# A change to a kernel

A Trainium2 kernel in raw Bass. Each change is traced through the code before it is run; then its result is given, and at the end why.

## The inputs

From the reference program:

~~~python
D_MODEL = 1024
BATCH = 1
SEQ = 2048
DEPTH = 1
HEAD_DIM = 64
N_Q_HEADS = 8
N_KV_HEADS = 2
GROUP = N_Q_HEADS // N_KV_HEADS
ATTN_WIDTH = N_Q_HEADS * HEAD_DIM
KV_WIDTH = N_KV_HEADS * HEAD_DIM
WINDOW = 128
BLOCK = 128
ROT_DIM = HEAD_DIM // 4
ROPE_THETA = 500000.0
CONV_WIDTH = D_MODEL - ATTN_WIDTH
CONV_K = 3
MIX_WIDTH = ATTN_WIDTH + CONV_WIDTH
IN_SPLITS = [ATTN_WIDTH, KV_WIDTH, KV_WIDTH, ATTN_WIDTH,
             CONV_WIDTH, CONV_WIDTH, CONV_WIDTH, CONV_WIDTH]
IN_WIDTH = sum(IN_SPLITS)
EPS = 1e-5
kernel_name = "hybrid_swa_sink_shortconv_block"
_drawn_inputs = setup_inputs
def setup_inputs(seed: int = 0) -> dict:
    key = jax.random.key(seed)
    ks = jax.random.split(key, 8)
    f32 = jnp.float32
    x = jax.random.normal(ks[0], (BATCH, SEQ, D_MODEL), f32)
    norm_g = 1.0 + 0.02 * jax.random.normal(ks[1], (D_MODEL,), f32)
    w_in = jax.random.normal(ks[2], (D_MODEL, IN_WIDTH), f32) * D_MODEL ** -0.5
    sinks = 0.5 * jax.random.normal(ks[3], (N_Q_HEADS,), f32)
    conv_w = jax.random.normal(ks[4], (CONV_K, CONV_WIDTH), f32) * CONV_K ** -0.5
    w_out = jax.random.normal(ks[5], (MIX_WIDTH, D_MODEL), f32) * MIX_WIDTH ** -0.5
    final_g = 1.0 + 0.02 * jax.random.normal(ks[6], (D_MODEL,), f32)
    return {"x": x, "norm_g": norm_g, "w_in": w_in, "sinks": sinks,
            "conv_w": conv_w, "w_out": w_out, "final_g": final_g}
def setup_inputs(seed=0):
    import zlib
    import numpy as np
    out = dict(_drawn_inputs(seed))
    spreads = {}
    factors = {'norm_g': 3.397, 'sinks': 64.0, 'final_g': 7.503}
    for name, (base, spread) in spreads.items():
        noise = np.random.default_rng([zlib.crc32(name.encode()), seed]).standard_normal(out[name].shape)
        drawn = base * np.exp(spread * noise) if base else spread * noise
        out[name] = __import__('jax').numpy.asarray(drawn.astype(out[name].dtype))
    for name, factor in factors.items():
        out[name] = (out[name] * factor).astype(out[name].dtype)
    return out
~~~

## The kernel

This version passes the check below. Parts that the changes do not touch are left out, as marked.

~~~python
from contextlib import ExitStack
import concourse.bass as bass
from concourse import mybir
ALU = mybir.AluOpType
ACT = mybir.ActivationFunctionType
F32 = mybir.dt.float32
F32R = mybir.dt.float32r
P = 128
D_MODEL = 1024
SEQ = 2048
HEAD_DIM = 64
N_Q_HEADS = 8
N_KV_HEADS = 2
GROUP = N_Q_HEADS // N_KV_HEADS
CONV_K = 3
ROT_DIM = HEAD_DIM // 4
EPS = 1e-5
SCALE = HEAD_DIM ** -0.5
MASKED = -3.0e38
T = 512
CHUNKS = SEQ // T
BLOCKS = T // P
KT = D_MODEL // P
PAIRS = N_Q_HEADS // 2
CONVS = 4
UNITS = N_KV_HEADS * BLOCKS
COL = {"Q": 0, "K": 4, "V": 5, "A": 6, "B": 10, "C": 14, "H": 18, "G": 22}
ITEMS = [("K", 0), ("V", 0), ("Q", 0), ("Q", 1),
# ... lines 29 to 35 left out
N = len(ITEMS)
N_IN = N - KT
RING3 = [j % 3 for j in range(N - 1)] + [1]
MADE = [i for i in ITEMS if i[0] in "BA"]
MIX_TILE = {i: (i[1] if i[0] == "A" else PAIRS + i[1]) for i in MADE}
GATES = [i for i in ITEMS if i[0] in "GA"]
ROPED = [i for i in ITEMS if i[0] in "KQ"]
KQV = [i for i in ITEMS if i[0] in "KQV"]
FROM_ACT = [i for i in ITEMS if i[0] in "KVQHGA"]
V_TURN = 3
HEAD = 10
QK_SLOT = [7 + 2 * u for u in range(UNITS)]
TURN_SLOT = [s + 2 for s in QK_SLOT]
PV_SLOT = [s + 3 for s in QK_SLOT]
SQUARE_SLOT = [14 + k for k in range(KT)]
SUM_SLOT, POWER_SLOT = 23, N_IN + 2
HIGH_SLOT = [N_IN] + [N_IN + k for k in range(KT - 1)]
LOW_SLOT = [s + 1 for s in HIGH_SLOT]
R_SUM_SLOT = 2
FINISH_SLOT = [4, 5, 5, 6, 7, 7, 8, 9]
STEPS_ROPE = 4
STEPS_CONV = 6
STEPS_H = 2
def at(c, per, k):
    return c * per + k
def primed(c, per, k):
    return c * per + per + k
def wait_alone(eng, sem, value, passed):
    eng.wait_ge(sem, value)
    eng.sem_inc(passed, 1)
def before(j):
    for back in (0, 1):
        for i in range(j - 1 if not back else N - 1, -1, -1):
            if RING3[i] == RING3[j]:
                return i, back
def hybrid_layer(nc, x_t, g_in_t, w_items, sinks, taps_t, g_fin_t, rope, out_t):
    with ExitStack() as ctx:
        def sb(name, shape, dt=F32):
            return ctx.enter_context(nc.sbuf_tensor(name, shape, dt))
        def ps(name, shape):
            return ctx.enter_context(nc.psum_tensor(name, shape, F32))
        def sem(name):
            return ctx.enter_context(nc.semaphore(name))
# ... lines 79 to 84 left out
        x_next = sb("x_next", [P, KT, T])
# ... lines 86 to 99 left out
        u_tail = sb("u_tail", [P, CONVS, CONV_K - 1])
        y = sb("y", [P, T])
        th = sb("th", [P, T])
        sq = sb("sq", [P, 2, T])
        acc = sb("acc", [P, T])
        r_all = sb("r_all", [P, T])
        ones = sb("ones", [P, P])
        ident = sb("ident", [P, P])
        band = sb("band", [P, 2 * P])
        band_0 = sb("band_0", [P, 2 * P])
        g_in = sb("g_in", [P, KT])
        g_fin = sb("g_fin", [P, KT])
        taps = sb("taps", [P, CONV_K, CONVS])
        sink = sb("sink", [P, N_Q_HEADS])
        neg_sink = sb("neg_sink", [P, N_Q_HEADS])
# ... lines 115 to 117 left out
        row_sum = sb("row_sum", [P, GROUP])
        denom = sb("denom", [P, GROUP])
        inv = sb("inv", [P, GROUP])
        minus_half = sb("minus_half", [P, 1])
        ps_proj = [ps(f"ps_proj{i}", [P, T]) for i in range(3)]
        ps_s = ps("ps_s", [P, 2, T])
        ps_t = ps("ps_t", [P, 2, T])
# ... lines 125 to 127 left out
        consts_in = sem("consts_in")
# ... lines 129 to 137 left out
        p_turned = sem("p_turned")
        pv_done = sem("pv_done")
        summed = sem("summed")
        w_hi = sem("w_hi")
        copied = sem("copied")
        kq_hi = sem("kq_hi")
        v_hi = sem("v_hi")
# ... lines 145 to 149 left out
        tanh_done = sem("tanh_done")
        mix_hi_done = sem("mix_hi_done")
        xn_hi_done = sem("xn_hi_done")
        squared = sem("squared")
        w_lo = sem("w_lo")
        rope_step = sem("rope_step")
        kq_lo = sem("kq_lo")
# ... lines 157 to 163 left out
        conv_step = sem("conv_step")
        silu_done = sem("silu_done")
# ... lines 166 to 170 left out
        finished = sem("finished")
        added_up = sem("added_up")
        mean_done = sem("mean_done")
        last_finished = sem("last_finished")
        signs = sem("signs")
        consts_made = sem("consts_made")
        r_done = sem("r_done")
# ... lines 178 to 180 left out
        g_scaled = sem("g_scaled")
        y_scaled = sem("y_scaled")
        band_done = sem("band_done")
        pool_passed = sem("pool_passed")
# ... lines 185 to 196 left out
        def norm_in(c):
            return 2 * c
        def norm_fin(c):
            return 2 * c + 3
        NORMS = 2 * CHUNKS
        def by_chunk(eng, slots):
            slots(0, range(HEAD), True)
            with eng.Fori(0, CHUNKS - 1) as c:
                slots(c, range(HEAD, N), False)
                slots(c + 1, range(HEAD), False)
            slots(CHUNKS - 1, range(HEAD, N), True)
        block = ctx.enter_context(nc.Block())
        @block.sync
        def _(sp):
            def load_x_first(k):
                sp.dma_start(x_next[:, k], x_t[0, :, k]).then_inc(x_first[k], 16)
            sp.dma_start(g_in[:, :], g_in_t).then_inc(g_in_sbuf, 16)
            load_x_first(0)
            def slots(c, these, edge):
                for j in these:
                    i, back = before(j)
                    count, per = came(j)
                    sp.wait_ge(w_lo, primed(c, N, i + 1 - N * back))
                    sp.dma_start(w_raw[:, RING3[j]], w_items[j]).then_inc(w_in_sbuf[RING3[j]], 16)
                    if j == 0 and these.start == 0 and edge:
                        for k in range(1, KT):
                            load_x_first(k)
                    if j == 1:
                        sp.wait_ge(rope_step, primed(c, STEPS_ROPE * len(ROPED), 0))
                        sp.dma_start(rope_t[:, :, :], rope[:, bass.ds(c, 1)].rearrange("p o a t -> p (o a) t"))\
                            .then_inc(rope_in, 16)
            by_chunk(sp, slots)
            for n in range(KT):
                sp.wait_ge(last_finished, n + 1)
                sp.dma_start(out_t[CHUNKS - 1, :, n], h[:, n]).then_inc(stored_last, 16)
            sp.wait_ge(stored_last, 16 * KT)
        @block.gpsimd
        def _(pool):
            pool.dma_start(sink[:, :], sinks.partition_broadcast(P)).then_inc(consts_in, 16)
            pool.dma_start(g_fin[:, :], g_fin_t).then_inc(consts_in, 16)
            pool.dma_start(taps[:, :, :], taps_t).then_inc(consts_in, 16)
            pool.memset(ident[:, :], 0.0).then_inc(consts_made, 1)
            pool.memset(minus_half[:, :], -0.5).then_inc(consts_made, 1)
            pool.memset(ones[:, :], 1.0).then_inc(consts_made, 1)
            pool.memset(u_tail[:, :, :], 0.0).then_inc(consts_made, 1)
            pool.memset(band[:, :], 0.0).then_inc(consts_made, 1)
            pool.wait_ge(consts_made, 5)
            pool.affine_select(out=ident[:, :], in_=ident[:, :], compare_op=ALU.not_equal, fill=1.0,
                               base=0, pattern=[[-1, P]], channel_multiplier=1).then_inc(consts_made, 1)
            pool.affine_select(out=band[:, :], in_=band[:, :], compare_op=ALU.is_ge, fill=MASKED,
                               base=-1, pattern=[[1, 2 * P]], channel_multiplier=-1).then_inc(consts_made, 1)
            pool.wait_ge(consts_made, 7)
            pool.affine_select(out=band[:, :], in_=band[:, :], compare_op=ALU.is_ge, fill=MASKED,
                               base=P, pattern=[[-1, 2 * P]], channel_multiplier=1).then_inc(consts_made, 1)
            pool.memset(band_0[:, 0:P], MASKED).then_inc(consts_made, 1)
            pool.wait_ge(consts_made, 9)
            pool.tensor_copy(band_0[:, P:], band[:, P:]).then_inc(consts_made, 1)
            pool.sem_inc(band_done, 1)
            pool.dma_start(h[:, :, :], x_t[0]).then_inc(h_in_sbuf, 16)
            def inverse_norm(number, dst):
                wait_alone(pool, mean_done, number, pool_passed)
                pool.tensor_tensor(dst[:, :], acc[:, :], minus_half[:, :].broadcast_to([P, T]), ALU.pow)\
                    .then_inc(r_done, 1)
            def was_copied(c, j):
                wait_alone(pool, copied, primed(c, len(FROM_ACT), FROM_ACT.index(ITEMS[j]) + 1), pool_passed)
            def times_r(tile, done):
                pool.tensor_tensor(tile, tile, r_all[:, :], ALU.mult).then_inc(done, 1)
            def scale_rope(c):
                wait_alone(pool, rope_in, at(c, 16, 16), pool_passed)
                wait_alone(pool, r_done, at(c, 2, 1 if isinstance(c, int) and c == 0 else 0), pool_passed)
                pool.tensor_tensor(rope_t[:, :, :], rope_t[:, :, :],
                                   r_all[:, None, :].broadcast_to([P, 2, T]), ALU.mult)\
                    .then_inc(rope_scaled, 1)
            def scale_h(c, j):
                was_copied(c, j)
                times_r(by_r[:, :], h_scaled)
                wait_alone(pool, h_scaled, at(c, STEPS_H * CONVS, STEPS_H * ITEMS[j][1] + 1), pool_passed)
                times_r(by_r[:, :], h_scaled)
            def slots(c, these, edge):
                for s in these:
                    if s == 1:
                        if edge:
                            inverse_norm(1, r_all)
                        scale_rope(c)
                    if s >= 1:
                        kind, n = ITEMS[s - 1]
                        if kind == "V":
                            was_copied(c, s - 1)
                            times_r(kq_raw[:, 1], v_scaled)
                        elif kind == "H":
                            scale_h(c, s - 1)
                        elif kind in "GA":
                            was_copied(c, s - 1)
                            times_r(by_r[:, :], g_scaled)
                        elif kind == "C":
                            wait_alone(pool, conv_step, primed(c, STEPS_CONV * CONVS, STEPS_CONV * n + 5),
                                       pool_passed)
                            times_r(y[:, :], y_scaled)
                    if s == R_SUM_SLOT and not edge:
                        inverse_norm(norm_fin(c - 1), acc)
                    if s == HEAD and not edge:
                        wait_alone(pool, xn_lo_done, at(c, KT, KT), pool_passed)
                        pool.dma_start(x_next[:, :, :], x_t[bass.ds(c + 1, 1)].rearrange("c p k t -> p (c k) t"))\
                            .then_inc(x_in, 16)
                    if s == TURN_SLOT[BLOCKS] and not edge:
                        wait_alone(pool, max_done, at(c, UNITS * GROUP, (BLOCKS + 1) * GROUP), pool_passed)
                        pool.tensor_copy(band_0[:, 0:P], band[:, 0:P]).then_inc(band_done, 1)
                    if s == POWER_SLOT and not edge:
                        wait_alone(pool, g_scaled, at(c, len(GATES), len(GATES)), pool_passed)
                        inverse_norm(norm_in(c + 1), r_all)
                    if s == HEAD - 1 and not edge:
                        wait_alone(pool, finished, at(c, KT, 0), pool_passed)
                        pool.dma_start(out_t[bass.ds(c - 1, 1)].rearrange("c p k t -> p (c k) t"), h[:, :, :])\
                            .then_inc(stored, 16)
                        wait_alone(pool, stored, at(c, 16, 0), pool_passed)
                        pool.dma_start(h[:, :, :], x_t[bass.ds(c, 1)].rearrange("c p k t -> p (c k) t"))\
                            .then_inc(h_in_sbuf, 16)
            by_chunk(pool, slots)
            pool.wait_ge(mean_done, NORMS)
            pool.tensor_tensor(acc[:, :], acc[:, :], minus_half[:, :].broadcast_to([P, T]), ALU.pow)\
                .then_inc(r_done, 1)
            pool.wait_ge(stored, 16 * (CHUNKS - 1))
        @block.scalar
        def _(act):
            def split_w(c, j):
                count, per = came(j)
                act.wait_ge(w_in_sbuf[RING3[j]], at(c, 16 * per, 16 * count))
                act.wait_ge(proj_done, primed(c, N, j - 1))
                act.activation(w_split[:, j % 2, 0], w_raw[:, RING3[j]], ACT.Copy).then_inc(w_hi, 1)
            def square(number, k, src):
                if k >= 2:
                    act.wait_ge(added_up, (KT - 1) * (number - 1) + max(1, k - 2))
                elif not (isinstance(number, int) and number == 1):
                    act.wait_ge(added_up, (KT - 1) * (number - 1))
                act.activation(sq[:, k % 2], src[:, k], ACT.Square).then_inc(squared, 1)
            def x_high(c, k):
                act.activation(xn_hi[:, k], x_next[:, k], ACT.Copy, scale=g_in[:, k:k + 1])\
                    .then_inc(xn_hi_done, 1)
            def copy_out(c, j):
                kind, n = ITEMS[j]
                if (kind, n) not in FROM_ACT:
                    return
# ... lines 339 to 343 left out
                else:
                    dst = by_r[:, :]
                    if kind == "G":
                        act.wait_ge(conv_step, primed(c, STEPS_CONV * CONVS, STEPS_CONV * n + 2))
                    else:
                        gates = len([i for i in ITEMS[:j] if i in GATES])
                        act.wait_ge(silu_done, primed(c, len(GATES), gates))
                act.activation(dst, ps_proj[RING3[j]][:, :], ACT.Copy).then_inc(copied, 1)
            def tanh(c, j):
                act.wait_ge(g_scaled, at(c, len(GATES), GATES.index(ITEMS[j]) + 1))
                act.activation(th[:, :], by_r[:, :], ACT.Tanh, scale=0.5).then_inc(tanh_done, 1)
            def high_part(c, j):
# ... lines 356 to 389 left out
            def exps(c, un):
                for i in range(GROUP):
                    act.wait_ge(max_done, at(c, UNITS * GROUP, un * GROUP + i + 1))
                    act.activation(probs[:, i], probs[:, i], ACT.Exp, bias=neg_max[:, i:i + 1],
                                   scale=-1.0, accum_out=row_sum[:, i:i + 1])
                act.wait_ge(off_done, at(c, UNITS, un + 1))
                act.activation(sink_exp[:, :], sink_off[:, :], ACT.Exp).then_inc(exp_done, 1)
            def probs_high(c, un):
                for kb in range(2):
                    act.wait_ge(p_turned, at(c, 2 * UNITS, 2 * un + kb + 1))
                    act.activation(pt_hi[:, kb], ps_t[:, kb], ACT.Copy).then_inc(pt_hi_done, 1)
            def copy_o(c, un):
                g, b = divmod(un, BLOCKS)
# ... lines 403 to 406 left out
                act.activation(attn[0:HEAD_DIM, pair, b * P:(b + 1) * P], o[HEAD_DIM:P, :, 0], ACT.Copy)\
                    .then_inc(o_copied, 1)
            act.sem_inc(copied, len(FROM_ACT))
            act.wait_ge(g_in_sbuf, 16)
            for k in range(KT):
                act.wait_ge(x_first[k], 16)
                x_high(0, k)
                if k == 0:
                    split_w(0, 0)
                if k == 4:
                    split_w(0, 1)
                if k >= 1:
                    square(1, k - 1, x_next)
            square(1, KT - 1, x_next)
            def slots(c, these, edge):
                for s in these:
                    if s + 1 == N and not edge:
                        split_w(c + 1, 0)
                    elif s + 1 < N and s != N_IN and not (s == 0 and edge):
                        split_w(c, s + 1)
                    if s >= 2 and s != N_IN + 1:
                        high_part(c, s - 2)
                    if s >= 1:
                        copy_out(c, s - 1)
                    if s == N_IN:
                        tanh(c, s - 1)
                        high_part(c, s - 1)
                        split_w(c, s + 1)
                    if s == V_TURN:
                        v_high(c)
                    if s in TURN_SLOT:
                        probs_high(c, TURN_SLOT.index(s))
                    if s in PV_SLOT:
                        copy_o(c, PV_SLOT.index(s))
                    if s - 1 in QK_SLOT:
                        normalize(c, QK_SLOT.index(s - 1))
                    if s in QK_SLOT:
                        exps(c, QK_SLOT.index(s))
                    if s >= 1 and ITEMS[s - 1] in GATES and s != N_IN:
                        tanh(c, s - 1)
                    if s == 0 and not edge:
                        act.wait_ge(h_added, primed(c, KT, 0))
                        square(norm_fin(c - 1), KT - 1, h)
                    if s > N_IN:
                        m = s - N_IN - 1
                        act.wait_ge(h_added, primed(c, KT, m + 1))
                        square(NORMS if edge else norm_fin(c), m, h)
                    if s in SQUARE_SLOT and not edge:
                        k = SQUARE_SLOT.index(s)
                        if k == 0:
                            act.wait_ge(x_in, at(c + 1, 16, 0))
                        square(norm_in(c + 1), k, x_next)
                    for k in range(KT):
                        if s == HIGH_SLOT[k] and not edge:
                            x_high(c + 1, k)
            by_chunk(act, slots)
# ... lines 463 to 465 left out
        def _(dve):
            def split_w(c, j):
                dve.wait_ge(w_hi, at(c, N, j + 1))
                dve.tensor_tensor(w_split[:, j % 2, 1], w_raw[:, RING3[j]],
                                  w_split[:, j % 2, 0].bitcast(F32), ALU.subtract).then_inc(w_lo, 1)
            def add_up(number, k):
                dve.wait_ge(squared, KT * (number - 1) + k + 1)
                if k == 1:
                    if not (isinstance(number, int) and number == 1):
                        dve.wait_ge(r_done, number - 1)
                    dve.tensor_tensor(acc[:, :], sq[:, 0], sq[:, 1], ALU.add).then_inc(added_up, 1)
                elif k > 1:
                    dve.wait_ge(added_up, (KT - 1) * (number - 1) + k - 1)
                    dve.tensor_tensor(acc[:, :], acc[:, :], sq[:, k % 2], ALU.add).then_inc(added_up, 1)
            def mean_square(number):
                dve.wait_ge(summed, number)
                dve.tensor_scalar(acc[:, :], ps_s[:, 0], 1.0 / D_MODEL, EPS, ALU.mult, ALU.add)\
                    .then_inc(mean_done, 1)
            def x_low(c, k):
                dve.wait_ge(xn_hi_done, at(c, KT, k + 1))
                dve.scalar_tensor_tensor(xn_lo[:, k], x_next[:, k], g_in[:, k:k + 1],
                                         xn_hi[:, k].bitcast(F32), ALU.mult, ALU.subtract)\
                    .then_inc(xn_lo_done, 1)
            def rotate(c, j):
# ... lines 490 to 495 left out
                if i == 0:
                    dve.wait_ge(rope_scaled, at(c, 1, 1))
                dve.wait_ge(copied, primed(c, len(FROM_ACT), FROM_ACT.index((kind, n)) + 1))
                dve.wait_ge(kq_lo, primed(c, len(ROPED), i))
                half = ROT_DIM // 2
                swap = [p ^ half if p < ROT_DIM else p for p in range(32)]
                dve.tensor_tensor(rot_a[:, :], src, rope_t[:, 0], ALU.mult).then_inc(rope_step, 1)
                dve.stream_shuffle(rot_b[:, :], src, swap).then_inc(rope_step, 1)
                dve.wait_ge(rope_step, primed(c, per, done + 2))
# ... lines 505 to 527 left out
            def gate(c, j):
# ... lines 529 to 531 left out
                dve.scalar_tensor_tensor(th[:, :], th[:, :], 1.0, by_r[:, :],
                                         ALU.add, ALU.mult).then_inc(silu_done, 1)
                if kind == "A":
                    dve.wait_ge(o_added, primed(c, UNITS, BLOCKS * (n // (GROUP // 2) + 1)))
                    dve.wait_ge(silu_done, primed(c, len(GATES), i + 1))
                    y_free(c, (kind, n))
                    dve.tensor_tensor(y[:, :], th[:, :], attn[:, n], ALU.mult).then_inc(made, 1)
                else:
                    dve.wait_ge(y_scaled, at(c, CONVS, n + 1))
                    dve.wait_ge(silu_done, primed(c, len(GATES), i + 1))
                    dve.tensor_tensor(y[:, :], th[:, :], y[:, :], ALU.mult).then_inc(gated, 1)
            def times_b(c, j):
                n = ITEMS[j][1]
                dve.wait_ge(proj_done, primed(c, N, j + 1))
                dve.wait_ge(gated, at(c, CONVS, n + 1))
                dve.tensor_tensor(y[:, :], ps_proj[RING3[j]][:, :], y[:, :], ALU.mult).then_inc(made, 1)
            def add_h(c, m):
                if m == 0:
                    dve.wait_ge(h_in_sbuf, at(c, 16, 16))
                dve.wait_ge(proj_done, primed(c, N, N_IN + m + 1))
                dve.tensor_tensor(h[:, m], ps_proj[RING3[N_IN + m]][:, :], h[:, m], ALU.add)\
                    .then_inc(h_added, 1)
            def finish(k, done):
                dve.scalar_tensor_tensor(h[:, k], h[:, k], g_fin[:, k:k + 1], acc[:, :], ALU.mult, ALU.mult)\
                    .then_inc(done, 1)
            def low_part(c, j):
                kind, n = ITEMS[j]
                lo, hi = slice(0, HEAD_DIM), slice(HEAD_DIM, P)
                if kind in "KQ":
                    dve.wait_ge(kq_hi, at(c, len(ROPED), ROPED.index((kind, n)) + 1))
                if kind == "K":
                    for kv, own in enumerate((lo, hi)):
# ... lines 564 to 572 left out
                elif kind in "BA":
                    k = MIX_TILE[kind, n]
                    dve.wait_ge(mix_hi_done, at(c, len(MADE), MADE.index((kind, n)) + 1))
                    dve.scalar_tensor_tensor(mix_lo[:, k], y[:, :], 0.5, mix_hi[:, k].bitcast(F32),
                                             ALU.mult, ALU.subtract).then_inc(mix_lo_done, 1)
# ... lines 578 to 603 left out
            def probs_low(c, un):
                for kb in range(2):
                    dve.wait_ge(pt_hi_done, at(c, 2 * UNITS, 2 * un + kb + 1))
                    dve.tensor_tensor(pt_lo[:, kb], ps_t[:, kb], pt_hi[:, kb].bitcast(F32),
                                      ALU.subtract).then_inc(pt_lo_done, 1)
# ... lines 609 to 615 left out
                    ins = dve.tensor_tensor(dst, o[half, :, e], dst, ALU.add)
                ins.then_inc(o_added, 1)
            for primed_sem, per in ((w_lo, N), (rope_step, STEPS_ROPE * len(ROPED)),
                                    (conv_step, STEPS_CONV * CONVS), (silu_done, len(GATES)),
                                    (made, len(MADE)), (o_added, UNITS), (h_added, KT),
                                    (kq_lo, len(ROPED)), (mix_lo_done, len(MADE))):
                dve.sem_inc(primed_sem, per)
            dve.memset(k_st[:, :, T:T + P].bitcast(F32), 0.0)
            dve.memset(v_st[:, BLOCKS].bitcast(F32), 0.0).then_inc(signs, 1)
            dve.wait_ge(g_in_sbuf, 16)
            x_low(0, 0)
            split_w(0, 0)
            for k in range(1, KT):
                x_low(0, k)
                if k == 5:
                    split_w(0, 1)
                if k >= 2:
                    add_up(1, k - 1)
            add_up(1, KT - 1)
            dve.wait_ge(consts_in, 48)
            dve.tensor_scalar(neg_sink[:, :], sink[:, :], -1.0, None, ALU.mult).then_inc(signs, 1)
            dve.wait_ge(signs, 2)
            dve.wait_ge(consts_made, 10)
            def slots(c, these, edge):
                for s in these:
                    if s + 1 == N and not edge:
                        split_w(c + 1, 0)
                    elif s + 1 < N and s != N_IN and not (s == 0 and edge):
                        split_w(c, s + 1)
                    if s == 1 and edge:
                        mean_square(1)
                    if s < 2 and not edge:
                        add_up(norm_fin(c - 1), KT - 2 + s)
                    if s == 0 and not edge:
                        add_h(c - 1, KT - 1)
                    if s > N_IN + 2:
                        add_up(NORMS if edge else norm_fin(c), s - N_IN - 2)
                    if s > N_IN:
                        add_h(c, s - N_IN - 1)
                    if s - 1 in SQUARE_SLOT[1:] and not edge:
                        add_up(norm_in(c + 1), SQUARE_SLOT.index(s - 1))
                    if s - 1 in QK_SLOT:
                        denominators(c, QK_SLOT.index(s - 1))
                    if s in TURN_SLOT:
                        probs_low(c, TURN_SLOT.index(s))
                    if s in QK_SLOT:
                        maxima(c, QK_SLOT.index(s))
                    if s in PV_SLOT:
                        add_o(c, PV_SLOT.index(s))
                    if s >= 2 and s != N_IN + 1:
                        low_part(c, s - 2)
                    if s >= 1:
                        kind, n = ITEMS[s - 1]
                        if kind in "KQ":
                            rotate(c, s - 1)
                        elif kind == "C":
                            convolve(c, n)
                        elif kind in "GA":
                            gate(c, s - 1)
                        elif kind == "B":
                            times_b(c, s - 1)
                    if s == N_IN:
                        low_part(c, s - 1)
                        split_w(c, s + 1)
                    if s == V_TURN:
                        v_low(c)
                    if s == R_SUM_SLOT and not edge:
                        mean_square(norm_fin(c - 1))
                    if s == SUM_SLOT and not edge:
                        mean_square(norm_in(c + 1))
                    for k in range(KT):
                        if s == FINISH_SLOT[k] and not edge:
                            if k == 0:
                                dve.wait_ge(r_done, norm_fin(c - 1))
                            finish(k, finished)
                        if s == LOW_SLOT[k] and not edge:
                            x_low(c + 1, k)
            by_chunk(dve, slots)
            add_up(NORMS, KT - 2)
            add_h(CHUNKS - 1, KT - 1)
            mean_square(NORMS)
            dve.wait_ge(r_done, NORMS)
            for k in range(KT):
                finish(k, last_finished)
        @block.tensor
        def _(pe):
            def product(c, j):
                kind, n = ITEMS[j]
                i, back = before(j)
                pe.wait_ge(w_lo, primed(c, N, j + 1))
                bank_free, per, k = released(i)
                pe.wait_ge(bank_free, primed(c, per, k - per * back))
                hi, lo = (mix_hi, mix_lo) if kind == "O" else (xn_hi, xn_lo)
                order = [MIX_TILE[i] for i in MADE] if kind == "O" else range(KT)
                for a, k in enumerate(order):
                    if j == 0:
                        pe.wait_ge(xn_lo_done, at(c, KT, k + 1))
                    if kind == "O" and n == 0:
                        pe.wait_ge(mix_lo_done, primed(c, len(MADE), a + 1))
                    for b, (w, v) in enumerate(((0, hi), (0, lo), (1, hi))):
                        mm = pe.matmul(ps_proj[RING3[j]][:, :], w_split[:, j % 2, w, k], v[:, k],
                                       start=a == 0 and b == 0, stop=a == KT - 1 and b == 2)
                mm.then_inc(proj_done, 1)
            def turn_v(c):
                pe.wait_ge(v_scaled, at(c, 1, 1))
                pe.wait_ge(o_added, primed(c, UNITS, 0))
                for b in range(BLOCKS):
                    mm = pe.transpose(ps_o[:, b * P:(b + 1) * P], kq_raw[:, 1, b * P:(b + 1) * P], ident[:, :])
                mm.then_inc(v_turned, 1)
            def scores(c, un):
                g, b = divmod(un, BLOCKS)
                pe.wait_ge(kq_lo, primed(c, len(ROPED), 1 + (g + 1) * GROUP // 2))
                if un == 0:
                    pe.wait_ge(mean_done, at(c, 2, 1))
                for i in range(GROUP):
                    for part in range(2):
                        mm = pe.matmul(ps_s[:, i // 2, (i % 2) * 2 * P:(i % 2 + 1) * 2 * P],
                                       q_st[:, g * GROUP + i, b * P:(b + 1) * P],
                                       k_st[:, 2 * g + part, b * P:(b + 2) * P],
                                       start=part == 0, stop=part == 1)
                mm.then_inc(qk_done, 1)
            def turn_p(c, un):
                pe.wait_ge(p_ready, at(c, UNITS, un + 1))
                for kb in range(2):
                    for i in range(GROUP):
                        mm = pe.transpose(ps_t[:, kb, i * P:(i + 1) * P], probs[:, i, kb * P:(kb + 1) * P],
                                          ident[:, :])
                    mm.then_inc(p_turned, 1)
            def values(c, un):
                g, b = divmod(un, BLOCKS)
                if un == 0:
                    pe.wait_ge(v_lo, at(c, 1, 1))
                else:
                    pe.wait_ge(o_added, primed(c, UNITS, un))
                for kb in range(2):
                    pe.wait_ge(pt_lo_done, at(c, 2 * UNITS, 2 * un + kb + 1))
                    for part, pt in enumerate((pt_hi, pt_lo)):
                        mm = pe.matmul(ps_o[:, :],
                                       v_st[:, b + kb, g].rearrange("p a d -> p (a d)"), pt[:, kb],
                                       start=kb == 0 and part == 0, stop=kb == 1 and part == 1)
                mm.then_inc(pv_done, 1)
            def sums(number):
                last = isinstance(number, int) and number == NORMS
                parts = (acc[:, :], sq[:, (KT - 1) % 2]) if last else (acc[:, :],)
                for i, part in enumerate(parts):
                    if not last:
                        pe.wait_ge(added_up, (KT - 1) * number)
                    elif i == 0:
                        pe.wait_ge(added_up, (KT - 1) * (number - 1) + KT - 2)
                    else:
                        pe.wait_ge(squared, KT * number)
                    mm = pe.matmul(ps_s[:, 0], ones[:, :], part, start=i == 0, stop=i == len(parts) - 1)
                mm.then_inc(summed, 1)
            pe.sem_inc(proj_done, N)
            def slots(c, these, edge):
                for s in these:
                    if s == 1 and edge:
                        pe.wait_ge(consts_made, 8)
                        sums(1)
                    if s == R_SUM_SLOT and not edge:
                        sums(norm_fin(c - 1))
                    if s == V_TURN:
                        turn_v(c)
                    if s in PV_SLOT:
                        values(c, PV_SLOT.index(s))
                    if s in TURN_SLOT:
                        turn_p(c, TURN_SLOT.index(s))
                    if s in QK_SLOT:
                        scores(c, QK_SLOT.index(s))
                    if s == SUM_SLOT and not edge:
                        sums(norm_in(c + 1))
                    product(c, s)
            by_chunk(pe, slots)
            sums(NORMS)
def rope_tables():
    import numpy as np
    half = ROT_DIM // 2
    inv_freq = np.float32(500000.0) ** (-np.arange(0, ROT_DIM, 2, dtype=np.float32) / np.float32(ROT_DIM))
    ang = np.arange(SEQ, dtype=np.float32)[None, :] * inv_freq.astype(np.float32)[:, None]
    cos, sin = np.cos(ang.astype(np.float64)), np.sin(ang.astype(np.float64))
    table = np.zeros((2, HEAD_DIM, SEQ), np.float64)
    table[0] = 1.0
    table[0, :ROT_DIM] = np.concatenate([cos, cos])
    table[1, :ROT_DIM] = np.concatenate([-sin, sin])
    table = np.concatenate([table] * (P // HEAD_DIM), axis=1).reshape(2, P, CHUNKS, T)
    return np.ascontiguousarray(table.transpose(1, 2, 0, 3).astype(np.float32))
def kernel(**inputs):
# ... lines 803 to 820 left out
    for name, a in laid_out.items():
        a = np.ascontiguousarray(a)
        arrays[f"in_{name}"] = a
        args.append(nc.dram_tensor(f"in_{name}", a.shape, mybir.dt.from_np(a.dtype), kind="ExternalInput").ap())
    args.append(nc.dram_tensor("out_0", (CHUNKS, P, KT, T), F32, kind="ExternalOutput").ap())
# ... lines 826 to 829 left out
~~~

## The check

Each version is built for the chip and then run in the instruction-level simulator with its race detector on. The run must end, and the outputs must be finite and agree with the reference within bounds. A version can fail by a data race, a semaphore race, a deadlock, NaN or inf, wrong values, a read of memory that it has not written, or a refusal by the build. The simulator fills memory that was never written with NaN and refuses most reads of bytes that still belong to an earlier tile.

## Change 1, to the kernel above

~~~diff
--- before.py
+++ after.py
@@ -48,10 +48,10 @@
 TURN_SLOT = [s + 2 for s in QK_SLOT]
 PV_SLOT = [s + 3 for s in QK_SLOT]
 SQUARE_SLOT = [14 + k for k in range(KT)]
-SUM_SLOT, POWER_SLOT = 23, N_IN + 2
+SUM_SLOT, SPREAD_SLOT, COPY_SLOT = 23, 25, N_IN + 1
 HIGH_SLOT = [N_IN] + [N_IN + k for k in range(KT - 1)]
 LOW_SLOT = [s + 1 for s in HIGH_SLOT]
-R_SUM_SLOT = 2
+R_SUM_SLOT, R_SPREAD_SLOT = 2, 3
 FINISH_SLOT = [4, 5, 5, 6, 7, 7, 8, 9]
 STEPS_ROPE = 4
 STEPS_CONV = 6
@@ -103,7 +103,7 @@
         sq = sb("sq", [P, 2, T])
         acc = sb("acc", [P, T])
         r_all = sb("r_all", [P, T])
-        ones = sb("ones", [P, P])
+        ones = sb("ones", [P, 1])
         ident = sb("ident", [P, P])
         band = sb("band", [P, 2 * P])
         band_0 = sb("band_0", [P, 2 * P])
@@ -118,7 +118,9 @@
         row_sum = sb("row_sum", [P, GROUP])
         denom = sb("denom", [P, GROUP])
         inv = sb("inv", [P, GROUP])
-        minus_half = sb("minus_half", [P, 1])
+        mean = sb("mean", [P, BLOCKS])
+        r = sb("r", [P, BLOCKS])
+        minus_half = sb("minus_half", [P, BLOCKS])
         ps_proj = [ps(f"ps_proj{i}", [P, T]) for i in range(3)]
         ps_s = ps("ps_s", [P, 2, T])
         ps_t = ps("ps_t", [P, 2, T])
@@ -138,6 +140,7 @@
         p_turned = sem("p_turned")
         pv_done = sem("pv_done")
         summed = sem("summed")
+        spread = sem("spread")
         w_hi = sem("w_hi")
         copied = sem("copied")
         kq_hi = sem("kq_hi")
@@ -150,6 +153,8 @@
         tanh_done = sem("tanh_done")
         mix_hi_done = sem("mix_hi_done")
         xn_hi_done = sem("xn_hi_done")
+        r_copied = sem("r_copied")
+        one_made = sem("one_made")
         squared = sem("squared")
         w_lo = sem("w_lo")
         rope_step = sem("rope_step")
@@ -232,38 +237,36 @@
             sp.wait_ge(stored_last, 16 * KT)
         @block.gpsimd
         def _(pool):
+            pool.memset(u_tail[:, :, :], 0.0).then_inc(consts_made, 1)
             pool.dma_start(sink[:, :], sinks.partition_broadcast(P)).then_inc(consts_in, 16)
             pool.dma_start(g_fin[:, :], g_fin_t).then_inc(consts_in, 16)
             pool.dma_start(taps[:, :, :], taps_t).then_inc(consts_in, 16)
             pool.memset(ident[:, :], 0.0).then_inc(consts_made, 1)
             pool.memset(minus_half[:, :], -0.5).then_inc(consts_made, 1)
-            pool.memset(ones[:, :], 1.0).then_inc(consts_made, 1)
-            pool.memset(u_tail[:, :, :], 0.0).then_inc(consts_made, 1)
             pool.memset(band[:, :], 0.0).then_inc(consts_made, 1)
-            pool.wait_ge(consts_made, 5)
+            pool.wait_ge(consts_made, 4)
             pool.affine_select(out=ident[:, :], in_=ident[:, :], compare_op=ALU.not_equal, fill=1.0,
                                base=0, pattern=[[-1, P]], channel_multiplier=1).then_inc(consts_made, 1)
             pool.affine_select(out=band[:, :], in_=band[:, :], compare_op=ALU.is_ge, fill=MASKED,
                                base=-1, pattern=[[1, 2 * P]], channel_multiplier=-1).then_inc(consts_made, 1)
-            pool.wait_ge(consts_made, 7)
+            pool.wait_ge(consts_made, 6)
             pool.affine_select(out=band[:, :], in_=band[:, :], compare_op=ALU.is_ge, fill=MASKED,
                                base=P, pattern=[[-1, 2 * P]], channel_multiplier=1).then_inc(consts_made, 1)
             pool.memset(band_0[:, 0:P], MASKED).then_inc(consts_made, 1)
-            pool.wait_ge(consts_made, 9)
+            pool.wait_ge(consts_made, 8)
             pool.tensor_copy(band_0[:, P:], band[:, P:]).then_inc(consts_made, 1)
             pool.sem_inc(band_done, 1)
             pool.dma_start(h[:, :, :], x_t[0]).then_inc(h_in_sbuf, 16)
-            def inverse_norm(number, dst):
+            def inverse_norm(number):
                 wait_alone(pool, mean_done, number, pool_passed)
-                pool.tensor_tensor(dst[:, :], acc[:, :], minus_half[:, :].broadcast_to([P, T]), ALU.pow)\
-                    .then_inc(r_done, 1)
+                pool.tensor_tensor(r[:, :], mean[:, :], minus_half[:, :], ALU.pow).then_inc(r_done, 1)
             def was_copied(c, j):
                 wait_alone(pool, copied, primed(c, len(FROM_ACT), FROM_ACT.index(ITEMS[j]) + 1), pool_passed)
             def times_r(tile, done):
                 pool.tensor_tensor(tile, tile, r_all[:, :], ALU.mult).then_inc(done, 1)
             def scale_rope(c):
                 wait_alone(pool, rope_in, at(c, 16, 16), pool_passed)
-                wait_alone(pool, r_done, at(c, 2, 1 if isinstance(c, int) and c == 0 else 0), pool_passed)
+                wait_alone(pool, r_copied, at(c, 1, 1), pool_passed)
                 pool.tensor_tensor(rope_t[:, :, :], rope_t[:, :, :],
                                    r_all[:, None, :].broadcast_to([P, 2, T]), ALU.mult)\
                     .then_inc(rope_scaled, 1)
@@ -276,7 +279,7 @@
                 for s in these:
                     if s == 1:
                         if edge:
-                            inverse_norm(1, r_all)
+                            inverse_norm(1)
                         scale_rope(c)
                     if s >= 1:
                         kind, n = ITEMS[s - 1]
@@ -293,7 +296,7 @@
                                        pool_passed)
                             times_r(y[:, :], y_scaled)
                     if s == R_SUM_SLOT and not edge:
-                        inverse_norm(norm_fin(c - 1), acc)
+                        inverse_norm(norm_fin(c - 1))
                     if s == HEAD and not edge:
                         wait_alone(pool, xn_lo_done, at(c, KT, KT), pool_passed)
                         pool.dma_start(x_next[:, :, :], x_t[bass.ds(c + 1, 1)].rearrange("c p k t -> p (c k) t"))\
@@ -301,11 +304,10 @@
                     if s == TURN_SLOT[BLOCKS] and not edge:
                         wait_alone(pool, max_done, at(c, UNITS * GROUP, (BLOCKS + 1) * GROUP), pool_passed)
                         pool.tensor_copy(band_0[:, 0:P], band[:, 0:P]).then_inc(band_done, 1)
-                    if s == POWER_SLOT and not edge:
-                        wait_alone(pool, g_scaled, at(c, len(GATES), len(GATES)), pool_passed)
-                        inverse_norm(norm_in(c + 1), r_all)
+                    if s == SUM_SLOT and not edge:
+                        inverse_norm(norm_in(c + 1))
                     if s == HEAD - 1 and not edge:
-                        wait_alone(pool, finished, at(c, KT, 0), pool_passed)
+                        wait_alone(pool, finished, primed(c, KT, 0), pool_passed)
                         pool.dma_start(out_t[bass.ds(c - 1, 1)].rearrange("c p k t -> p (c k) t"), h[:, :, :])\
                             .then_inc(stored, 16)
                         wait_alone(pool, stored, at(c, 16, 0), pool_passed)
@@ -313,8 +315,7 @@
                             .then_inc(h_in_sbuf, 16)
             by_chunk(pool, slots)
             pool.wait_ge(mean_done, NORMS)
-            pool.tensor_tensor(acc[:, :], acc[:, :], minus_half[:, :].broadcast_to([P, T]), ALU.pow)\
-                .then_inc(r_done, 1)
+            pool.tensor_tensor(r[:, :], mean[:, :], minus_half[:, :], ALU.pow).then_inc(r_done, 1)
             pool.wait_ge(stored, 16 * (CHUNKS - 1))
         @block.scalar
         def _(act):
@@ -332,6 +333,9 @@
             def x_high(c, k):
                 act.activation(xn_hi[:, k], x_next[:, k], ACT.Copy, scale=g_in[:, k:k + 1])\
                     .then_inc(xn_hi_done, 1)
+            def copy_r(number):
+                act.wait_ge(spread, number)
+                act.activation(r_all[:, :], ps_s[:, 1], ACT.Copy).then_inc(r_copied, 1)
             def copy_out(c, j):
                 kind, n = ITEMS[j]
                 if (kind, n) not in FROM_ACT:
@@ -407,17 +411,18 @@
                 act.activation(attn[0:HEAD_DIM, pair, b * P:(b + 1) * P], o[HEAD_DIM:P, :, 0], ACT.Copy)\
                     .then_inc(o_copied, 1)
             act.sem_inc(copied, len(FROM_ACT))
+            act.wait_ge(consts_made, 1)
+            act.activation(ones[:, :], u_tail[:, 0, 0:1], ACT.Exp).then_inc(one_made, 1)
             act.wait_ge(g_in_sbuf, 16)
             for k in range(KT):
                 act.wait_ge(x_first[k], 16)
                 x_high(0, k)
                 if k == 0:
                     split_w(0, 0)
-                if k == 4:
+                if k == KT - 2:
                     split_w(0, 1)
-                if k >= 1:
-                    square(1, k - 1, x_next)
-            square(1, KT - 1, x_next)
+            for k in range(KT):
+                square(1, k, x_next)
             def slots(c, these, edge):
                 for s in these:
                     if s + 1 == N and not edge:
@@ -444,6 +449,8 @@
                         exps(c, QK_SLOT.index(s))
                     if s >= 1 and ITEMS[s - 1] in GATES and s != N_IN:
                         tanh(c, s - 1)
+                    if s == 1 and edge:
+                        copy_r(1)
                     if s == 0 and not edge:
                         act.wait_ge(h_added, primed(c, KT, 0))
                         square(norm_fin(c - 1), KT - 1, h)
@@ -456,6 +463,8 @@
                         if k == 0:
                             act.wait_ge(x_in, at(c + 1, 16, 0))
                         square(norm_in(c + 1), k, x_next)
+                    if s == COPY_SLOT and not edge:
+                        copy_r(norm_in(c + 1))
                     for k in range(KT):
                         if s == HIGH_SLOT[k] and not edge:
                             x_high(c + 1, k)
@@ -471,15 +480,13 @@
             def add_up(number, k):
                 dve.wait_ge(squared, KT * (number - 1) + k + 1)
                 if k == 1:
-                    if not (isinstance(number, int) and number == 1):
-                        dve.wait_ge(r_done, number - 1)
                     dve.tensor_tensor(acc[:, :], sq[:, 0], sq[:, 1], ALU.add).then_inc(added_up, 1)
                 elif k > 1:
                     dve.wait_ge(added_up, (KT - 1) * (number - 1) + k - 1)
                     dve.tensor_tensor(acc[:, :], acc[:, :], sq[:, k % 2], ALU.add).then_inc(added_up, 1)
             def mean_square(number):
                 dve.wait_ge(summed, number)
-                dve.tensor_scalar(acc[:, :], ps_s[:, 0], 1.0 / D_MODEL, EPS, ALU.mult, ALU.add)\
+                dve.tensor_scalar(mean[:, :], ps_s[:, 0, 0:BLOCKS], 1.0 / D_MODEL, EPS, ALU.mult, ALU.add)\
                     .then_inc(mean_done, 1)
             def x_low(c, k):
                 dve.wait_ge(xn_hi_done, at(c, KT, k + 1))
@@ -552,7 +559,7 @@
                 dve.tensor_tensor(h[:, m], ps_proj[RING3[N_IN + m]][:, :], h[:, m], ALU.add)\
                     .then_inc(h_added, 1)
             def finish(k, done):
-                dve.scalar_tensor_tensor(h[:, k], h[:, k], g_fin[:, k:k + 1], acc[:, :], ALU.mult, ALU.mult)\
+                dve.scalar_tensor_tensor(h[:, k], h[:, k], g_fin[:, k:k + 1], ps_t[:, 1], ALU.mult, ALU.mult)\
                     .then_inc(done, 1)
             def low_part(c, j):
                 kind, n = ITEMS[j]
@@ -616,7 +623,7 @@
                     ins = dve.tensor_tensor(dst, o[half, :, e], dst, ALU.add)
                 ins.then_inc(o_added, 1)
             for primed_sem, per in ((w_lo, N), (rope_step, STEPS_ROPE * len(ROPED)),
-                                    (conv_step, STEPS_CONV * CONVS), (silu_done, len(GATES)),
+                                    (conv_step, STEPS_CONV * CONVS), (finished, KT), (silu_done, len(GATES)),
                                     (made, len(MADE)), (o_added, UNITS), (h_added, KT),
                                     (kq_lo, len(ROPED)), (mix_lo_done, len(MADE))):
                 dve.sem_inc(primed_sem, per)
@@ -627,15 +634,10 @@
             split_w(0, 0)
             for k in range(1, KT):
                 x_low(0, k)
-                if k == 5:
+                if k == KT - 2:
                     split_w(0, 1)
-                if k >= 2:
-                    add_up(1, k - 1)
-            add_up(1, KT - 1)
-            dve.wait_ge(consts_in, 48)
-            dve.tensor_scalar(neg_sink[:, :], sink[:, :], -1.0, None, ALU.mult).then_inc(signs, 1)
-            dve.wait_ge(signs, 2)
-            dve.wait_ge(consts_made, 10)
+            for k in range(1, KT):
+                add_up(1, k)
             def slots(c, these, edge):
                 for s in these:
                     if s + 1 == N and not edge:
@@ -644,6 +646,9 @@
                         split_w(c, s + 1)
                     if s == 1 and edge:
                         mean_square(1)
+                        dve.wait_ge(consts_in, 48)
+                        dve.tensor_scalar(neg_sink[:, :], sink[:, :], -1.0, None, ALU.mult).then_inc(signs, 1)
+                        dve.wait_ge(signs, 2)
                     if s < 2 and not edge:
                         add_up(norm_fin(c - 1), KT - 2 + s)
                     if s == 0 and not edge:
@@ -686,7 +691,7 @@
                     for k in range(KT):
                         if s == FINISH_SLOT[k] and not edge:
                             if k == 0:
-                                dve.wait_ge(r_done, norm_fin(c - 1))
+                                dve.wait_ge(spread, norm_fin(c - 1))
                             finish(k, finished)
                         if s == LOW_SLOT[k] and not edge:
                             x_low(c + 1, k)
@@ -694,12 +699,12 @@
             add_up(NORMS, KT - 2)
             add_h(CHUNKS - 1, KT - 1)
             mean_square(NORMS)
-            dve.wait_ge(r_done, NORMS)
+            dve.wait_ge(spread, NORMS)
             for k in range(KT):
                 finish(k, last_finished)
         @block.tensor
         def _(pe):
-            def product(c, j):
+            def product(c, j, middle=None):
                 kind, n = ITEMS[j]
                 i, back = before(j)
                 pe.wait_ge(w_lo, primed(c, N, j + 1))
@@ -710,6 +715,8 @@
                 for a, k in enumerate(order):
                     if j == 0:
                         pe.wait_ge(xn_lo_done, at(c, KT, k + 1))
+                    if middle and a == KT - 3:
+                        middle()
                     if kind == "O" and n == 0:
                         pe.wait_ge(mix_lo_done, primed(c, len(MADE), a + 1))
                     for b, (w, v) in enumerate(((0, hi), (0, lo), (1, hi))):
@@ -727,6 +734,7 @@
                 pe.wait_ge(kq_lo, primed(c, len(ROPED), 1 + (g + 1) * GROUP // 2))
                 if un == 0:
                     pe.wait_ge(mean_done, at(c, 2, 1))
+                    pe.wait_ge(r_copied, at(c, 1, 1))
                 for i in range(GROUP):
                     for part in range(2):
                         mm = pe.matmul(ps_s[:, i // 2, (i % 2) * 2 * P:(i % 2 + 1) * 2 * P],
@@ -737,6 +745,8 @@
             def turn_p(c, un):
                 pe.wait_ge(p_ready, at(c, UNITS, un + 1))
                 for kb in range(2):
+                    if un == 0 and kb == 1:
+                        pe.wait_ge(finished, primed(c, KT, 0))
                     for i in range(GROUP):
                         mm = pe.transpose(ps_t[:, kb, i * P:(i + 1) * P], probs[:, i, kb * P:(kb + 1) * P],
                                           ident[:, :])
@@ -756,22 +766,29 @@
                 mm.then_inc(pv_done, 1)
             def sums(number):
                 last = isinstance(number, int) and number == NORMS
-                parts = (acc[:, :], sq[:, (KT - 1) % 2]) if last else (acc[:, :],)
-                for i, part in enumerate(parts):
-                    if not last:
-                        pe.wait_ge(added_up, (KT - 1) * number)
-                    elif i == 0:
-                        pe.wait_ge(added_up, (KT - 1) * (number - 1) + KT - 2)
-                    else:
-                        pe.wait_ge(squared, KT * number)
-                    mm = pe.matmul(ps_s[:, 0], ones[:, :], part, start=i == 0, stop=i == len(parts) - 1)
+                if last:
+                    pe.wait_ge(added_up, (KT - 1) * (number - 1) + KT - 2)
+                    pe.wait_ge(squared, KT * number)
+                else:
+                    pe.wait_ge(added_up, (KT - 1) * number)
+                parts = (acc, sq[:, (KT - 1) % 2]) if last else (acc,)
+                for t in range(BLOCKS):
+                    for i, part in enumerate(parts):
+                        mm = pe.matmul(ps_s[:, 0, t:t + 1], part[:, t * P:(t + 1) * P], ones[:, :],
+                                       start=i == 0, stop=i == len(parts) - 1)
                 mm.then_inc(summed, 1)
+            def spread_r(number, dst):
+                pe.wait_ge(r_done, number)
+                for t in range(BLOCKS):
+                    mm = pe.transpose(dst[:, t * P:(t + 1) * P], r[:, t:t + 1].broadcast_to([P, P]), ident[:, :])
+                mm.then_inc(spread, 1)
             pe.sem_inc(proj_done, N)
+            pe.wait_ge(one_made, 1)
             def slots(c, these, edge):
                 for s in these:
-                    if s == 1 and edge:
-                        pe.wait_ge(consts_made, 8)
-                        sums(1)
+                    if s == 2 and edge:
+                        pe.wait_ge(consts_made, 7)
+                        spread_r(1, ps_s[:, 1])
                     if s == R_SUM_SLOT and not edge:
                         sums(norm_fin(c - 1))
                     if s == V_TURN:
@@ -784,9 +801,14 @@
                         scores(c, QK_SLOT.index(s))
                     if s == SUM_SLOT and not edge:
                         sums(norm_in(c + 1))
-                    product(c, s)
+                    if s == R_SPREAD_SLOT and not edge:
+                        spread_r(norm_fin(c - 1), ps_t[:, 1])
+                    if s == SPREAD_SLOT and not edge:
+                        spread_r(norm_in(c + 1), ps_s[:, 1])
+                    product(c, s, (lambda: sums(1)) if s == 1 and edge else None)
             by_chunk(pe, slots)
             sums(NORMS)
+            spread_r(NORMS, ps_t[:, 1])
 def rope_tables():
     import numpy as np
     half = ROT_DIM // 2
~~~

### Trace

1. Hunks in order.
- Constants: `POWER_SLOT` goes; `SPREAD_SLOT` 25, `COPY_SLOT` N_IN+1 and `R_SPREAD_SLOT` 3 arrive. `FINISH_SLOT` is unchanged.
- `ones` becomes [P,1]; `mean` and `r` [P,4] are new; `minus_half` is [P,4].
- Semaphores `spread`, `r_copied`, `one_made` are added.
- Pool: the `u_tail` memset moves first, the `ones` memset goes, and `consts_made` counts drop by one. `inverse_norm` works on `mean` into `r`. `scale_rope` waits `r_copied`. The power for the next chunk moves to slot 23. The store of `h` waits `primed(c, KT, 0)`.
- ACT: makes `ones` by Exp of `u_tail`; `copy_r` moves `ps_s[:, 1]` to `r_all`; the first squares come after the loads.
- DVE: `add_up` loses a `r_done` wait; `mean_square` writes `mean`; `finish` reads `ps_t[:, 1]`; `finished` is primed with 8; the prelude loses its `consts_made` 10 wait.
- PE: `product` gets `middle`; `scores` waits `r_copied`; `turn_p` waits `finished` before kb 1 of unit 0; `sums` is per block; `spread_r` is new.

2. Start-up constants. Pool counts: u_tail 1, ident 2, minus_half 3, band 4, wait 4, ident 5, band 6, wait 6, band 7, band_0 8, wait 8, copy 9. PE waits 7 before `ident`: since Pool passes its wait for 6 before issuing 7, `ident` is complete. ACT waits 1 for `u_tail`: could the ident memset meet it first? The Trainium skill's tensor-engine page calls GPSIMD strict FIFO per Q7, and an instruction completes only when all eight cores are done, so the first increment is u_tail's. `ones` = exp(0) = 1, and PE waits `one_made`.

3. Removed `dve.wait_ge(consts_made, 10)`. `pool.sem_inc(band_done, 1)` follows the `band_0` copy without waiting for its completion, so does anything else order it before the first maxima? Pool's later `r` instruction, in the same FIFO, raises `r_done`; PE waits that in `spread_r(1, ...)`, and `scores` follows on PE at slot 7. The maxima's waits are left out, yet they must read that unit's scores. The chain covers the copy on Pool's FIFO order, though the wait itself was dropped.

4. First norm, chunk 0. ACT slot 1: split_w(0,2), copy_out, `copy_r(1)` waiting spread 1. DVE slot 1: split_w(0,2), `mean_square(1)` waiting summed 1. PE slot 1: product 1 with `sums(1)` at a = 5, which waits added_up 7; those adds lie in the DVE prelude. Pool slot 1: mean_done 1, then r. PE slot 2: spread before product 2. Pool then takes r_copied 1, and rope_scaled releases rotate. No cycle appears. `sums` lands in ps_s bank 0 while the open group is in ps_proj bank 1, so no has_written bits are cleared.

5. Shapes. In `sums`, stationary [128,128], moving [128,1], output column t: token t*128+p gets its sum at [p,t]. In the last norm each t group closes before the next start, so clearing the bank's bits loses nothing. `spread_r`: in[j,i] = r[j,t], its transpose is r[j] along columns on all partitions, which is what `r_all` needs. The step-0 broadcast is a free-dimension step; the skill names no rule against it for fp32.

6. Reuse of `mean` and `r`. PE order alternates sums(n), spread(n): 1,1; 2 at slots 23,25; 3 at slots 2,3; and so on to 8. DVE writes mean n after sums(n), which follows spread(n-1), which waited r_done n-1. Pool writes r n after mean_done n, hence after spread(n-1) read it. Dropping add_up's `r_done` wait: acc is no longer written by the power, and its reader `sums` is before the mean and spread that precede the next use; the k = 1 add of a later norm could start ahead of the earlier `sums`. For norm 2, slot 15, DVE passed mean_square(1), which waited summed 1. For norm 3, m = 1 adds come at slot 29, after mean_square(2) at 23. Both ordered.

7. `r_all` overwritten at ACT slot 27. Its readers are Pool multiplies; ACT slot 26 has `tanh(c, s - 1)`, waiting g_scaled for item 25. If that item is the last gate, as the old slot logic implies (the list is partly left out), 8c+8 covers all Pool reads. ps_s bank 1: spread at 25 follows turn_p(7) at 23, whose p_ready follows the maxima. The next scores wait r_copied c+2.

8. `ps_t[:, 1]` now carries the final norm from slot 3 to the last `finish`. Question: does the new wait in `turn_p` sit where the DVE can satisfy it? Take c = 1, the first trip of the loop's second call. `primed(1, 8, 0)` = 16. Finished holds 8 from priming. Chunk 1 finishes by `FINISH_SLOT = [4, 5, 5, 6, 7, 7, 8, 9]`: k0 at slot 4 (9), k1 and k2 at 5 (11), k3 at 6 (12), k4 and k5 at 7 (14), k6 at 8 (15), k7 at slot 9 (16). So 16 needs the finish in slot 9.

9. QK_SLOT[0] = 7, so TURN_SLOT[0] = 9. The DVE's slot 9 body runs `if s in TURN_SLOT: probs_low(...)` well before the closing loop with `if s == FINISH_SLOT[k] and not edge`. `probs_low(1, 0)` with kb = 1 waits pt_hi_done at 16+2 = 18. That comes from ACT's `probs_high` kb = 1, which waits `p_turned` 18. That comes from PE's kb = 1 transposes in `turn_p(1, 0)`, which stand behind `pe.wait_ge(finished, 16)`. Finished is 15, and the sixteenth is behind probs_low on the DVE's in-order queue.

10. Is there any other increment of `finished`? Only the priming and `finish(k, finished)`; the tail uses `last_finished`. In chunk 0 the wait is 8 and priming meets it, so trouble begins in chunk 1. The kb = 0 turn passes, then PE, ACT and DVE stand still: PE on finished, ACT on p_turned, DVE on pt_hi_done. Timing cannot break the cycle.

11. Pool's store at slot 9 also waits 16, consistent with the priming, and merely stalls along with the rest.

12. Weighing. The start-up, the spread layout and the buffer reuse hold on the printed lines; the dropped consts wait leans on Pool's FIFO, a smaller doubt. The cycle of step 9 is certain on every schedule once chunk 1 reaches slot 9. The forecast is a hang in the second chunk.

Verdict before the run: it deadlocks (chance of passing: 3 in 100).

### Result

The version deadlocked.

~~~text
DeadlockException: Deadlock detected!
simulate(): machine quiescent with 31 timeline(s) still parked — deadlock:
  core 0 I-109: parked on SemWait { wait: SyncWait { sync_type: semaphore, id: 140, ant_name: Some("w_lo"), wait_mode: sem_ge_reg, wait_value: None, wait_reg: Some("SP_tmp_106") }, receive_overhead_ns: 0 }
  core 0 I-1480: parked on SemWait { wait: SyncWait { sync_type: semaphore, id: 121, ant_name: Some("p_turned"), wait_mode: sem_ge_reg, wait_value: None, wait_reg: Some("Activation_tmp_1477") }, receive_overhead_ns: 8 }
  core 0 I-2847: parked on SemWait { wait: SyncWait { sync_type: semaphore, id: 132, ant_name: Some("pt_hi_done"), wait_mode: sem_ge_reg, wait_value: None, wait_reg: Some("DVE_tmp_2844") }, receive_overhead_ns: 7 }
  core 0 I-4857: parked on SemWait { wait: SyncWait { sync_type: semaphore, id: 157, ant_name: Some("finished"), wait_mode: sem_ge_reg, wait_value: None, wait_reg: Some("PE_tmp_4564") }, receive_overhead_ns: 29 }
[cut]
~~~

## Trying a fix

Steps 8 to 10 found it. The parked `finished` wait is PE's in `turn_p`, `p_turned` is ACT's, and `pt_hi_done` is the DVE's. Every finish must precede slot 9's `probs_low`, so the last `FINISH_SLOT` entry becomes 8. The message is cut.

~~~diff
--- before.py
+++ after.py
@@ -53,5 +53,5 @@
 LOW_SLOT = [s + 1 for s in HIGH_SLOT]
 R_SUM_SLOT, R_SPREAD_SLOT = 2, 3
-FINISH_SLOT = [4, 5, 5, 6, 7, 7, 8, 9]
+FINISH_SLOT = [4, 5, 5, 6, 7, 7, 8, 8]
 STEPS_ROPE = 4
 STEPS_CONV = 6
~~~

Slot 8 ends with finishes six and seven, so `finished` reaches 16 in chunk 1 before the DVE enters slot 9, and PE's second turn can go on. Counts, buffers and the wait protecting `ps_t[:, 1]` stay as they are. The remaining risk is a fault hidden in later slots or the tail: the `band_0` copy, `r_all` reuse or the last norm. Their printed orderings appear sound, which favours a pass. Chance of passing: 86 in 100.

The patched version passed the check.

The pass confirms that the ring is gone and that no hidden fault stopped the patched version, which was not run on a chip. The patch cures the fault: the eighth finish, k = 7 (the "seven" above, counted from zero), now comes before `probs_low` on the DVE, and PE's wait still guards `ps_t[:, 1]`. It gives up the last finish's place in slot 9, no part of the change. Moving the finish loop ahead of `probs_low` is another place, not tried.

## Why change 1 failed

An engine's queue is in order, so a wait can be met only if no instruction ahead of the last increment that it needs waits, directly or through other engines, for work behind that wait. The Trainium skill's tensor-engine page gives ScalarE and VectorE strict FIFO queues and keeps TensorE's matmuls in program order, and its debugging page names unsatisfiable waits as a cause of hangs. Before the change `finish` read `acc`, and `turn_p` did not wait on `finished`, so a finish in slot 9 was harmless. The same program would hang a chip (not run).

The trace in hindsight. The forecast was right. Steps 8 to 10 decided it, and their counts recount correctly.

A false detail, step 6: the k = 1 add of norm 2 stands in slot 16, not 15, since `add_up` runs where `s - 1 in SQUARE_SLOT[1:]` and `SQUARE_SLOT[1]` is 15. The order it argues for holds all the same, because `mean_square(1)` stands in slot 1. Step 4 is too wide in saying that no bits are cleared: `start` in `sums` clears those of bank 0 of `ps_s`, and the bits of the open group in `ps_proj` are kept, which is all that its argument needs.

Steps 3 and 7 rest on left-out lines, the waits of `maxima` and a part of `ITEMS`, as they say. The patched version settles for the simulator the doubts on `spread_r`, `sums`, the dropped `add_up` wait and the start-up constants; all of those stand there unchanged.

To carry over. When a wait is added, find the increments that it needs, and check that on the engine that makes each of them no earlier instruction in program order waits, directly or through other engines, for work behind the new wait.
